# A change to a kernel

A Trainium2 kernel in Tile. Each change is traced through the code before it is run; then its result is given, and at the end why.

## The reference

~~~python
import math
import jax, jax.numpy as jnp
from jax import lax
import numpy as np
D_MODEL = 1024
BATCH = 1
SEQ = 512
DEPTH = 2
D_MIX = D_MODEL
D_A = D_MIX // 2
D_B = D_MIX - D_A
G_A = 8
DG_A = D_A // G_A
H_B = 8
DH_B = D_B // H_B
CHUNK = 128
Q_BLOCK = 128
PROJ_COLS = 2 * D_A + 3 * D_B
PEER_HEADS = 8
PEER_DK = 128
PEER_HALF = PEER_DK // 2
N_KEYS = 128
N_EXPERTS = N_KEYS * N_KEYS
PEER_TOPK = 16
PEER_TOK_BLOCK = 128
EPS = 1e-6
kernel_name = "hybrid_gmlp_stickbreak_peer_adaln"
def rms_norm(x, g):
    xf = x.astype(jnp.float32)
    y = xf * lax.rsqrt(jnp.mean(xf * xf, axis=-1, keepdims=True) + EPS)
    return (y * g.astype(jnp.float32)).astype(x.dtype)
def group_rms_norm(x, g, n_groups):
    shp = x.shape
    xg = x.reshape(shp[:-1] + (n_groups, shp[-1] // n_groups))
    xf = xg.astype(jnp.float32)
    y = xf * lax.rsqrt(jnp.mean(xf * xf, axis=-1, keepdims=True) + EPS)
    y = y.reshape(shp) * g.astype(jnp.float32)
    return y.astype(x.dtype)
def chunked_gmlp(u, v, w_s, b_s):
    B, T, _ = v.shape
    nc = T // CHUNK
    vg = v.reshape(B, nc, CHUNK, G_A, DG_A).astype(jnp.float32)
    mu = jnp.mean(vg, axis=-1, keepdims=True)
    var = jnp.mean(jnp.square(vg - mu), axis=-1, keepdims=True)
    vn = ((vg - mu) * lax.rsqrt(var + EPS)).astype(v.dtype)
    w_causal = jnp.tril(w_s)
    s = jnp.einsum("gts,bnsgd->bntgd", w_causal, vn)
    s = s + jnp.transpose(b_s)[None, None, :, :, None]
    return u * s.reshape(B, T, D_A)
def stick_breaking_attention(q, k, v):
    B, H, T, d = q.shape
    scale = 1.0 / math.sqrt(d)
    outs = []
    for i in range(T // Q_BLOCK):
        t0 = i * Q_BLOCK
        kend = t0 + Q_BLOCK
        qb = q[:, :, t0:kend]
        kb = k[:, :, :kend]
        vb = v[:, :, :kend]
        z = jnp.einsum("bhtd,bhsd->bhts", qb, kb).astype(jnp.float32) * scale
        t_idx = t0 + jnp.arange(Q_BLOCK)[:, None]
        s_idx = jnp.arange(kend)[None, :]
        mask = s_idx < t_idx
        log1m = jnp.where(mask, jax.nn.log_sigmoid(-z), 0.0)
        tail = lax.cumsum(log1m, axis=3, reverse=True) - log1m
        a = jnp.where(mask, jnp.exp(jax.nn.log_sigmoid(z) + tail), 0.0)
        outs.append(jnp.einsum("bhts,bhsd->bhtd", a.astype(v.dtype), vb))
    return jnp.concatenate(outs, axis=2)
def peer_layer(h, w_q, k1, k2, u_tab, v_tab):
    B, T, D = h.shape
    q = jnp.einsum("btd,dk->btk", h, w_q).reshape(B, T, PEER_HEADS, PEER_DK)
    q1, q2 = q[..., :PEER_HALF], q[..., PEER_HALF:]
    s1 = jnp.einsum("bthd,nd->bthn", q1, k1)
    s2 = jnp.einsum("bthd,nd->bthn", q2, k2)
    v1, i1 = lax.top_k(s1, PEER_TOPK)
    v2, i2 = lax.top_k(s2, PEER_TOPK)
    cand = (v1[..., :, None] + v2[..., None, :]).reshape(B, T, PEER_HEADS, PEER_TOPK * PEER_TOPK)
    cidx = (i1[..., :, None] * N_KEYS + i2[..., None, :]).reshape(B, T, PEER_HEADS, PEER_TOPK * PEER_TOPK)
    sc, pos = lax.top_k(cand, PEER_TOPK)
    eidx = jnp.take_along_axis(cidx, pos, axis=-1)
    g = jax.nn.softmax(sc.astype(jnp.float32), axis=-1).astype(h.dtype)
    n_blk = (B * T) // PEER_TOK_BLOCK
    HK = PEER_HEADS * PEER_TOPK
    h_blk = h.reshape(n_blk, PEER_TOK_BLOCK, D)
    idx_blk = eidx.reshape(n_blk, PEER_TOK_BLOCK, HK)
    g_blk = g.reshape(n_blk, PEER_TOK_BLOCK, HK)
    def eval_block(args):
        hb, ib, gb = args
        ue = jnp.take(u_tab, ib, axis=0)
        act = jax.nn.gelu(jnp.einsum("tkd,td->tk", ue, hb))
        ve = jnp.take(v_tab, ib, axis=0)
        return jnp.einsum("tk,tkd->td", gb * act, ve)
    y = lax.map(eval_block, (h_blk, idx_blk, g_blk))
    return y.reshape(B, T, D)
def setup_inputs(seed: int = 0) -> dict:
    key = jax.random.key(seed)
    ks = jax.random.split(key, 20)
    f = jnp.float32
    L = DEPTH
    x = jax.random.normal(ks[0], (BATCH, SEQ, D_MODEL), f)
    c = jax.random.normal(ks[1], (BATCH, D_MODEL), f)
    ada_w = jax.random.normal(ks[2], (L, D_MODEL, 6 * D_MODEL), f) * (0.5 * D_MODEL ** -0.5)
    ada_b = jax.random.normal(ks[3], (L, 6 * D_MODEL), f) * 0.02
    norm1_g = 1.0 + 0.02 * jax.random.normal(ks[4], (L, D_MODEL), f)
    norm2_g = 1.0 + 0.02 * jax.random.normal(ks[5], (L, D_MODEL), f)
    w_in = jax.random.normal(ks[6], (L, D_MODEL, PROJ_COLS), f) * D_MODEL ** -0.5
    sgu_w = jax.random.normal(ks[7], (L, G_A, CHUNK, CHUNK), f) * CHUNK ** -0.5
    sgu_b = 1.0 + 0.02 * jax.random.normal(ks[8], (L, G_A, CHUNK), f)
    out_norm_a = 1.0 + 0.02 * jax.random.normal(ks[9], (L, D_A), f)
    out_norm_b = 1.0 + 0.02 * jax.random.normal(ks[10], (L, D_B), f)
    w_out = jax.random.normal(ks[11], (L, D_MIX, D_MODEL), f) * D_MIX ** -0.5
    peer_wq = jax.random.normal(ks[12], (L, D_MODEL, PEER_HEADS * PEER_DK), f) * D_MODEL ** -0.5
    peer_k1 = jax.random.normal(ks[13], (L, N_KEYS, PEER_HALF), f) * PEER_HALF ** -0.5
    peer_k2 = jax.random.normal(ks[14], (L, N_KEYS, PEER_HALF), f) * PEER_HALF ** -0.5
    peer_u = jax.random.normal(ks[15], (L, N_EXPERTS, D_MODEL), f) * D_MODEL ** -0.5
    peer_v = jax.random.normal(ks[16], (L, N_EXPERTS, D_MODEL), f) * PEER_HEADS ** -0.5
    final_g = 1.0 + 0.02 * jax.random.normal(ks[17], (D_MODEL,), f)
    return {"x": x, "c": c, "ada_w": ada_w, "ada_b": ada_b, "norm1_g": norm1_g,
            "norm2_g": norm2_g, "w_in": w_in, "sgu_w": sgu_w, "sgu_b": sgu_b,
            "out_norm_a": out_norm_a, "out_norm_b": out_norm_b, "w_out": w_out,
            "peer_wq": peer_wq, "peer_k1": peer_k1, "peer_k2": peer_k2,
            "peer_u": peer_u, "peer_v": peer_v, "final_g": final_g}
def reference(x, c, ada_w, ada_b, norm1_g, norm2_g, w_in, sgu_w, sgu_b,
              out_norm_a, out_norm_b, w_out, peer_wq, peer_k1, peer_k2,
              peer_u, peer_v, final_g):
    B, T, D = x.shape
    c_act = jax.nn.silu(c)
    for l in range(DEPTH):
        mod = jnp.einsum("bd,de->be", c_act, ada_w[l]) + ada_b[l]
        sh1, sc1, gt1, sh2, sc2, gt2 = [m[:, None, :] for m in jnp.split(mod, 6, axis=-1)]
        h = rms_norm(x, norm1_g[l]) * (1.0 + sc1) + sh1
        proj = jnp.einsum("btd,dc->btc", h, w_in[l])
        u_a = jax.nn.gelu(proj[..., :D_A])
        v_a = jax.nn.gelu(proj[..., D_A:2 * D_A])
        q_b = proj[..., 2 * D_A:2 * D_A + D_B]
        k_b = proj[..., 2 * D_A + D_B:2 * D_A + 2 * D_B]
        v_b = proj[..., 2 * D_A + 2 * D_B:]
        y_a = chunked_gmlp(u_a, v_a, sgu_w[l], sgu_b[l])
        to_heads = lambda z: z.reshape(B, T, H_B, DH_B).transpose(0, 2, 1, 3)
        y_b = stick_breaking_attention(to_heads(q_b), to_heads(k_b), to_heads(v_b))
        y_b = y_b.transpose(0, 2, 1, 3).reshape(B, T, D_B)
        y_mix = jnp.concatenate([group_rms_norm(y_a, out_norm_a[l], G_A),
                                 group_rms_norm(y_b, out_norm_b[l], H_B)], axis=-1)
        x = x + gt1 * jnp.einsum("btc,cd->btd", y_mix, w_out[l])
        h2 = rms_norm(x, norm2_g[l]) * (1.0 + sc2) + sh2
        x = x + gt2 * peer_layer(h2, peer_wq[l], peer_k1[l], peer_k2[l], peer_u[l], peer_v[l])
    return rms_norm(x, final_g)
_drawn_inputs = setup_inputs
def setup_inputs(seed=0):
    import zlib
    import numpy as np
    out = dict(_drawn_inputs(seed))
    spreads = {}
    factors = {'norm1_g': 4.634,
     'norm2_g': 4.761,
     'sgu_b': 8.0,
     'out_norm_a': 6.804,
     'out_norm_b': 6.781,
     'final_g': 2.866}
    for name, (base, spread) in spreads.items():
        noise = np.random.default_rng([zlib.crc32(name.encode()), seed]).standard_normal(out[name].shape)
        drawn = base * np.exp(spread * noise) if base else spread * noise
        out[name] = __import__('jax').numpy.asarray(drawn.astype(out[name].dtype))
    for name, factor in factors.items():
        out[name] = (out[name] * factor).astype(out[name].dtype)
    return out
~~~

## The kernel

This version passes the check below. Parts that the changes do not touch are left out, as marked.

~~~python
from collections import deque
from contextlib import ExitStack
import concourse.bass as bass
import concourse.tile as tile
from concourse import mybir
from concourse._compat import with_exitstack
from concourse.masks import make_identity
F32 = mybir.dt.float32
F32R = mybir.dt.float32r
# ... lines 10 to 15 stand in the diff
PSUM = bass.MemoryType.PSUM
DRAM = bass.MemoryType.DRAM
P = 128
L = 2
NC = 8
T = 512
# ... lines 22 to 28 stand in the diff
STARTS = [sum(ROWS[:i]) for i in range(16)]
NCAND = sum(ROWS)
PROJ = ["va"] * 4 + ["u"] * 4 + ["vb"] * 4 + ["q", "k"] * 4
class Stream:
    def __init__(self, nc, raw, part, entries, dma_ahead, prep_ahead):
        self.nc, self.raw, self.part = nc, raw, part
        self.src, self.loaded, self.ready = deque(entries), deque(), deque()
        self.da, self.pa = dma_ahead, prep_ahead
    def _load(self):
        kind, ap = self.src.popleft()
        r = self.raw.tile([P, 1024], F32, tag="raw", name="raw")
        self.nc.sync.dma_start(r, ap)
        self.loaded.append((kind, r))
    def _prep(self):
        kind, r = self.loaded.popleft()
        pool = self.part[kind]
        hi = pool.tile([P, 1024], F32R, tag=f"{kind}hi", name=f"{kind}hi")
        lo = pool.tile([P, 1024], F32R, tag=f"{kind}lo", name=f"{kind}lo")
        self.nc.scalar.activation(hi, r, AF.Copy)
        self.nc.vector.tensor_sub(lo, r, hi.bitcast(F32))
        self.ready.append((hi, lo))
    def fill(self):
        while self.src and len(self.loaded) < self.da:
            self._load()
        while self.loaded and len(self.ready) < self.pa and self.loaded[0][0] in self.part:
# ... lines 54 to 56 left out
    def get(self):
        if not self.ready:
            if not self.loaded:
                self._load()
            self._prep()
        t = self.ready.popleft()
        self.fill()
        return t
@with_exitstack
def tile_trunk(ctx, tc, a, dbg=None):
    nc = tc.nc
    V, S, G, PE = nc.vector, nc.scalar, nc.gpsimd, nc.tensor
    def dump(name, t):
        if dbg is not None and name in dbg:
            nc.sync.dma_start(dbg[name], t)
    const = ctx.enter_context(tc.tile_pool(name="const", bufs=1))
    keep = ctx.enter_context(tc.tile_pool(name="keep", bufs=1))
    rawp = ctx.enter_context(tc.tile_pool(name="rawp", bufs=5))
    wp = ctx.enter_context(tc.tile_pool(name="wp", bufs=3))
    dram = ctx.enter_context(tc.tile_pool(name="dram", bufs=1, space=DRAM))
    ones = const.tile([P, P], F32, name="ones")
    G.memset(ones, 1.0)
    negones = const.tile([P, P], F32, name="negones")
    G.memset(negones, -1.0)
    negtri = const.tile([P, P], F32, name="negtri")
    G.affine_select(out=negtri, in_=negones, pattern=[[-1, P]], compare_op=ALU.is_ge, fill=0.0, base=0, channel_multiplier=1)
    blk = const.tile([P, P], F32, name="blk")
    G.memset(blk, 0.0)
    G.memset(blk[0:64, 0:64], 1.0)
    G.memset(blk[64:128, 64:128], 1.0)
    eps = const.tile([P, 1], F32, name="eps")
# ... lines 88 to 93 stand in the diff
    G.memset(hide, -1.0e30)
    G.affine_select(out=hide, in_=hide, pattern=[[-1, P]], compare_op=ALU.is_ge, fill=0.0, base=0, channel_multiplier=1)
    ioT = const.tile([P, NK, 16], F16, name="ioT")
    G.iota(ioT, pattern=[[1, NK], [0, 16]], base=0, channel_multiplier=0, allow_small_or_imprecise_dtypes=True)
    xT = keep.tile([P, NC, T], F32, name="xT")
    for c in range(NC):
        nc.scalar.dma_start(xT[:, c, :], a["xT"][:, c, :])
    gv = keep.tile([P, 5, NC], F32, name="gv")
    nc.gpsimd.dma_start(gv, a["gv"])
    ong = keep.tile([P, L, NC], F32, name="ong")
    nc.gpsimd.dma_start(ong, a["ong"])
    adab = keep.tile([P, L, 48], F32, name="adab")
    nc.gpsimd.dma_start(adab, a["ada_b"])
    ca = keep.tile([P, NC], F32, name="ca")
    nc.gpsimd.dma_start(ca, a["cT"])
    t1 = keep.tile([P, NC], F32, name="t1")
    S.activation(t1, ca, AF.Exp, scale=-1.0)
# ... lines 111 to 113 left out
    mod = [keep.tile([P, 48], F32, name=f"mod{l}") for l in range(L)]
    svec = [keep.tile([P, 2, NC], F32, name=f"svec{l}") for l in range(L)]
    hhi = keep.tile([P, NC, T], F32R, name="hhi")
    hlo = keep.tile([P, NC, T], F32R, name="hlo")
    hhi32 = hhi.bitcast(F32)
    def ada(l, s, adp, psum, tag):
        acc = adp.tile([P, 1024], F32, tag="acc", name="acc", bufs=1)
        for c in range(NC):
            r = adp.tile([P, 1024], F32, tag="adaw", name="adaw")
            nc.sync.dma_start(r, a["ada_w"][l, s, c])
            if c == 0:
                V.tensor_scalar_mul(acc, r, ca[:, 0:1])
            else:
                V.scalar_tensor_tensor(acc, r, ca[:, c : c + 1], acc, ALU.mult, ALU.add)
            yield 1.2
        ps = psum.tile([P, T], F32, tag=tag, name="adaps")
        for c in range(NC):
            PE.matmul(ps[:, c : c + 1], acc[:, c * P : (c + 1) * P], ones[:, 0:1], start=True, stop=True)
        V.tensor_add(mod[l][:, s * 8 : s * 8 + 8], ps[:, 0:8], adab[:, l, s * 8 : s * 8 + 8])
        if s in (1, 4):
            k = s // 3
            V.scalar_tensor_tensor(svec[l][:, k, :], mod[l][:, s * 8 : s * 8 + 8], 1.0, gv[:, 2 * k + l, :], ALU.add, ALU.mult)
        yield 0.3
    def run(gen):
        for _ in gen:
            pass
    def rstd_of(x3, tmp, psum, tag):
        ps = psum.tile([P, T], F32, tag=tag, name="ssq")
        for k in range(NC // 2):
            sq = [tmp.tile([P, T], F32, tag="sq", name="sq", bufs=4) for _ in range(2)]
            for j in range(2):
                S.activation(sq[j], x3[:, 2 * k + j, :], AF.Square)
            V.tensor_add(sq[0], sq[0], sq[1])
            PE.matmul(ps, ones, sq[0], start=(k == 0), stop=(k == NC // 2 - 1))
        ln = tmp.tile([P, T], F32, tag="rln", name="rln", bufs=1)
        S.activation(ln, ps, AF.Ln, scale=1.0 / 1024.0, bias=eps)
        r = tmp.tile([P, T], F32, tag="rstd", name="rstd", bufs=1)
        S.activation(r, ln, AF.Exp, scale=-0.5)
        return r
    def modulated(l, k, tmp, psum, tag):
        r = rstd_of(xT, tmp, psum, tag)
        for c in range(NC):
            h = tmp.tile([P, T], F32, tag="hpre", name="hpre", bufs=2)
            V.scalar_tensor_tensor(h, xT[:, c, :], svec[l][:, k, c : c + 1], r, ALU.mult, ALU.mult)
# ... lines 158 to 168 stand in the diff
            tmp = st.enter_context(tc.tile_pool(name="mxt", bufs=2))
            pj = st.enter_context(tc.tile_pool(name="pj", bufs=4, space=PSUM))
            pz = st.enter_context(tc.tile_pool(name="pz", bufs=3, space=PSUM))
            py = st.enter_context(tc.tile_pool(name="py", bufs=1, space=PSUM))
            if l == 0:
                adp = st.enter_context(tc.tile_pool(name="adp", bufs=2))
                run(ada(0, 0, adp, pj, "pj"))
                run(ada(0, 1, adp, pj, "pj"))
                rest = [ada(0, s, adp, pj, "pj") for s in (2, 3, 4, 5)]
            else:
                rest = []
            def some_ada(n):
                for _ in range(n):
                    while rest and next(rest[0], None) is None:
                        rest.pop(0)
            wT = mx.tile([P, 8, P], F32, name="wT")
            nc.gpsimd.dma_start(wT, a["sgu_w"][l])
            G.affine_select(out=wT, in_=wT, pattern=[[0, 8], [1, P]], compare_op=ALU.is_ge, fill=0.0, base=0, channel_multiplier=-1)
            bT = mx.tile([P, 4, P], F32, name="bT")
            nc.gpsimd.dma_start(bT, a["sgu_b"][l])
            modulated(l, 0, tmp, pj, "pj")
            if l == 0:
                dump("hhi", hhi32)
# ... lines 192 to 196 left out
            def natural(dst, func):
                ps = [pj.tile([P, T], F32, tag="pj", name="pnat") for _ in range(4)]
                for pr in range(4):
                    w = ws.get()
                    for cc in range(2):
                        c = 2 * pr + cc
                        ww = slice(cc * T, (cc + 1) * T)
                        for tb in range(4):
                            tt = slice(tb * P, (tb + 1) * P)
                            PE.matmul(ps[tb], hhi[:, c, tt], w[0][:, ww], start=(c == 0), stop=False)
                            PE.matmul(ps[tb], hhi[:, c, tt], w[1][:, ww], start=False, stop=False)
                            PE.matmul(ps[tb], hlo[:, c, tt], w[0][:, ww], start=False, stop=(c == 7))
                            if tb % 2 == 1:
                                yield
                for tb in range(4):
                    S.activation(dst[:, tb, :], ps[tb], func)
            def block(dst, func, scale=1.0):
                w = ws.get()
# ... lines 215 to 278 left out
            UN = [[(3, 0), (2, P)], [(1, 0)], [(0, 0)]]
            def attn(j, ypair):
                units = [(2 * j + e, u) for e in range(2) for u in range(3)]
                state = {}
                def s1(k):
                    h, u = units[k]
                    rows = slice(64 * (h % 2), 64 * (h % 2) + 64)
# ... lines 286 to 297 left out
                def s2(k):
                    h, u = units[k]
                    z, pt, n = state[k]
                    for i, o in UN[u]:
                        w = T - P * i
                        PE.matmul(z[:, o : o + w], negtri, pt[:, o : o + w], start=False, stop=(i == 3), skip_group_check=True)
                        later = [(k2, i2, o2) for k2 in range(k - u, k + 1) for i2, o2 in UN[units[k2][1]] if i2 > i]
                        for q, (k2, i2, o2) in enumerate(later):
                            w2 = T - P * i2
                            PE.matmul(z[:, o + w - w2 : o + w], negones, state[k2][1][:, o2 : o2 + w2], start=False, stop=(q == len(later) - 1), skip_group_check=True)
                    at = tmp.tile([P, T], F32, tag="at", name="at", bufs=3)
                    S.activation(at[:, :n], z[:, :n], AF.Exp)
                    state[k] = (at, pt, n)
                def s3(k):
                    h, u = units[k]
                    at = state[k][0]
                    rows = slice(64 * (h % 2), 64 * (h % 2) + 64)
                    for i, o in UN[u]:
                        PE.matmul(ypair[rows, i * P :], vb[:, i, h * 64 : (h + 1) * 64], at[:, o : o + T - P * i], start=(i == 3), stop=(i == 0), skip_group_check=True)
                for k in range(8):
# ... lines 318 to 323 left out
                    yield
            def weave(main, side, n):
                for _ in main:
                    for _ in range(n):
                        next(side, None)
                run(side)
            def side(j):
                yield from gmlp(j)
                if j < 3:
                    yield from qk(j + 1)
            for j in range(4):
                ypair = py.tile([P, T], F32, tag="y", name="ypair")
                weave(attn(j, ypair), side(j), 2)
                S.activation(y[:, 4 + j, :], ypair, AF.Copy)
                group_rms(4 + j)
                some_ada(4)
            some_ada(99)
            if l == 0:
                dump("y", y)
            for c in range(NC):
                split_y(c)
            for d in range(NC):
                w = ws.get()
                ps = pj.tile([P, T], F32, tag="pj", name="pout")
                for c in range(NC):
                    mm3(ps, w, c, c, c == 0, c == NC - 1)
# ... lines 350 to 367 stand in the diff
                modulated(l, 1, tmp, psA, "A")
                for h in range(H):
                    w = ws.get()
                    ps = psA.tile([P, T], F32, tag="A", name="pq")
                    for c in range(NC):
# ... lines 373 to 384 stand in the diff
                            v, ix, row = tv[:, tb, h, b, :], ti[:, tb, h, b, :], ss[:, r, :]
                            V.max(v[:, 0:8], row)
                            V.max_index(ix[:, 0:8], v[:, 0:8], row)
# ... lines 388 to 393 stand in the diff
            with ExitStack() as s2:
                cs = s2.enter_context(tc.tile_pool(name="cs", bufs=1))
                tmp = s2.enter_context(tc.tile_pool(name="ct", bufs=1))
                oh = s2.enter_context(tc.tile_pool(name="oh", bufs=2))
                stg = s2.enter_context(tc.tile_pool(name="stg", bufs=2))
                psG = s2.enter_context(tc.tile_pool(name="psG", bufs=3, space=PSUM))
                psT = s2.enter_context(tc.tile_pool(name="psT", bufs=2, space=PSUM))
                stE = cs.tile([P, 16, P], F16, name="stE")
                dsE = cs.tile([P, 16, P], F16, name="dsE")
                ioJ = cs.tile([P, 16, P], F16, name="ioJ")
                for i in range(16):
                    G.memset(stE[:, i, :], float(STARTS[i]))
                    G.memset(dsE[:, i, :], float(STARTS[i] - STARTS[i - 1]) if i else 0.0)
                    G.memset(ioJ[:, i, :], float(i))
                idx = [None] * 4
                def tree(t, out):
                    for n in (8, 4, 2):
                        V.tensor_tensor(t[:, 0:n, :], t[:, 0:n, :], t[:, n : 2 * n, :], op=ALU.add)
                    V.tensor_tensor(out, t[:, 0, :], t[:, 1, :], op=ALU.add)
                def route(tb):
                    i1 = cs.tile([P, 16, 8], F16, tag="i1", name="i1")
                    i2 = cs.tile([P, 16, 8], F16, tag="i2", name="i2")
                    V.tensor_copy(i1, ti[:, tb, :, 0, :].rearrange("p h i -> p i h"))
                    V.tensor_copy(i2, ti[:, tb, :, 1, :].rearrange("p h i -> p i h"))
# ... lines 418 to 420 left out
                    cand = tmp.tile([P, 8, NCAND], F32, tag="cand", name="cand")
                    for i in range(8):
                        n = ROWS[i]
                        V.tensor_tensor(cand[:, :, STARTS[i] : STARTS[i] + n], tv[:, tb, :, 1, 0:n], tv[:, tb, :, 0, i : i + 1].to_broadcast([P, 8, n]), op=ALU.add)
                    V.tensor_tensor(cand[:, :, STARTS[8] :], tv[:, tb, :, 0, 8:16], tv[:, tb, :, 1, 0:1].to_broadcast([P, 8, 8]), op=ALU.add)
                    yield 2.0
                    sc = tmp.tile([P, 8, 16], F32, tag="sc2", name="sc2")
                    ps = tmp.tile([P, 8, 16], U32, tag="pos", name="pos")
                    for h in range(H):
# ... lines 430 to 435 left out
                        yield 0.6
                    ex = tmp.tile([P, 8, 16], F32, tag="ex", name="ex")
                    V.tensor_tensor(ex, sc, sc[:, :, 0:1].to_broadcast([P, 8, 16]), op=ALU.subtract)
                    S.activation(ex, ex, AF.Exp)
                    pf = tmp.tile([P, 1, P], F16, tag="pf", name="pf")
                    V.tensor_copy(pf[:, 0, :], ps.rearrange("p h k -> p (h k)"))
                    pk = tmp.tile([P, 4, P], F16, tag="pk", name="pk", bufs=2)
                    ge = tmp.tile([P, 16, P], F16, tag="ge", name="ge")
                    V.tensor_tensor(ge, pf.to_broadcast([P, 16, P]), stE, op=ALU.is_ge)
                    yield 1.5
                    pr = tmp.tile([P, 16, P], F16, tag="pr", name="pr")
                    k4 = lambda t: t.rearrange("p i (h k) -> p i h k", h=8)
                    bc = lambda t: t.unsqueeze(3).to_broadcast([P, 16, 8, 16])
                    V.tensor_tensor(k4(pr), k4(ge), bc(d1), op=ALU.mult)
                    yield 2.2
                    tree(pr, pk[:, 0, :])
                    yield 1.3
                    V.tensor_tensor(ge, ge, dsE, op=ALU.mult)
                    bb = tmp.tile([P, 1, P], F16, tag="bb", name="bb")
                    tree(ge, bb[:, 0, :])
                    V.tensor_sub(bb, pf, bb)
                    yield 2.6
                    V.tensor_tensor(ge, bb.to_broadcast([P, 16, P]), ioJ, op=ALU.is_equal)
                    V.tensor_tensor(k4(pr), k4(ge), bc(i2), op=ALU.mult)
# ... lines 460 to 465 stand in the diff
                    V.tensor_tensor(ex, ex, sm.unsqueeze(2).to_broadcast([P, 8, 16]), op=ALU.mult)
# ... lines 467 to 472 stand in the diff
                        nc.sync.dma_start(dbg["pk"][tb], pk)
                    pt = psT.tile([P, 4, P], F32, tag="T", name="pt")
                    for k in range(4):
                        PE.matmul(pt[:, k, :], pk[:, k, :], ident, start=True, stop=True)
                    it = cs.tile([P, 4, P], F16, tag="it", name="it", bufs=2)
                    S.activation(it, pt, AF.Copy)
                    idx[tb] = it
                    yield 1.0
                def build(tb):
                    for q in range(4):
                        sg = stg.tile([P, NK, 32], F32, tag="sg", name="sg")
                        for e in range(2):
                            tt = slice(q * 32 + e * 16, q * 32 + e * 16 + 16)
                            bc = lambda k: idx[tb][:, k : k + 1, tt].to_broadcast([P, NK, 16])
                            o1 = oh.tile([P, NK, 16], F16, tag="o1", name="o1")
                            o2 = oh.tile([P, NK, 16], F16, tag="o2", name="o2", bufs=1)
                            gh = oh.tile([P, NK, 16], F16, tag="gh", name="gh")
                            gl = oh.tile([P, NK, 16], F16, tag="gl", name="gl")
                            V.tensor_tensor(o1, ioT, bc(0), op=ALU.is_equal)
                            V.tensor_tensor(o2, ioT, bc(1), op=ALU.is_equal)
                            yield 2.2
                            V.tensor_tensor(gh, o2, bc(2), op=ALU.mult)
                            V.tensor_tensor(gl, o2, bc(3), op=ALU.mult)
                            yield 2.2
                            for t4 in range(4):
                                pg = psG.tile([P, 4, NK], F32, tag="G", name="pg")
                                for j in range(4):
                                    t = 4 * t4 + j
                                    PE.matmul(pg[:, j, :], gh[:, :, t], o1[:, :, t], start=True, stop=False)
                                    PE.matmul(pg[:, j, :], gl[:, :, t], o1[:, :, t], start=False, stop=True)
                                S.activation(sg[:, :, e * 16 + 4 * t4 : e * 16 + 4 * t4 + 4], pg.rearrange("p t i -> p i t"), AF.Copy, scale=1.0 / GSC)
# ... lines 504 to 597 stand in the diff
    with ExitStack() as st:
        tmp = st.enter_context(tc.tile_pool(name="ft", bufs=2))
        ps = st.enter_context(tc.tile_pool(name="fps", bufs=2, space=PSUM))
        r = rstd_of(xT, tmp, ps, "A")
        for c in range(NC):
            o = tmp.tile([P, T], F32, tag="o", name="o", bufs=3)
            V.scalar_tensor_tensor(o, xT[:, c, :], gv[:, 4, c : c + 1], r, ALU.mult, ALU.mult)
            nc.sync.dma_start(a["out"][:, c, :], o)
def layout(x, c, ada_w, ada_b, norm1_g, norm2_g, w_in, sgu_w, sgu_b, out_norm_a, out_norm_b, w_out, peer_wq, peer_k1, peer_k2, peer_u, peer_v, final_g):
    import numpy as np
    A = lambda v: np.asarray(v)
    x, c, ada_w, ada_b, w_in, sgu_w, sgu_b, w_out, peer_wq = map(A, (x, c, ada_w, ada_b, w_in, sgu_w, sgu_b, w_out, peer_wq))
    cols = lambda v: A(v).reshape(NC, P).T
    r = {}
    r["xT"] = x[0].T.reshape(NC, P, T).transpose(1, 0, 2)
    r["cT"] = cols(c[0])
    r["gv"] = np.stack([cols(A(norm1_g)[0]), cols(A(norm1_g)[1]), cols(A(norm2_g)[0]), cols(A(norm2_g)[1]), cols(final_g)], axis=1)
    r["ong"] = np.stack([cols(np.concatenate([A(out_norm_a)[l], A(out_norm_b)[l]])) for l in range(L)], axis=1)
    r["ada_b"] = ada_b.reshape(L, 48, P).transpose(2, 0, 1)
    r["ada_w"] = ada_w.reshape(L, NC, P, 6, 1024).transpose(0, 3, 1, 2, 4)
    def blocks(w):
        n = w.shape[1] // P
        return w.reshape(NC, P, n, P).transpose(2, 1, 0, 3).reshape(n, P, 1024)
    def natural(w):
        return w.reshape(4, 2, P, T).transpose(0, 2, 1, 3).reshape(4, P, 1024)
    allw = []
    for l in range(L):
        w = w_in[l]
        q, k = blocks(w[:, 1024:1536]), blocks(w[:, 1536:2048])
        qk = np.stack([q, k], axis=1).reshape(8, P, 1024)
        allw.append(np.concatenate([natural(w[:, 512:1024]), blocks(w[:, 0:512]), natural(w[:, 2048:2560]), qk, blocks(w_out[l]), blocks(peer_wq[l])]))
    r["w_all"] = np.stack(allw)
    r["sgu_w"] = sgu_w.transpose(0, 3, 1, 2)
    r["sgu_b"] = np.repeat(sgu_b.reshape(L, 4, 2, P).transpose(0, 2, 1, 3), 64, axis=1)
# ... lines 632 to 638 stand in the diff
    from concourse.bass_utils import run_bass_kernel_spmd as _run
    arrays = layout(**inputs)
    nc = _bacc.Bacc("TRN2", target_bir_lowering=False, num_devices=1)
    aps = {k: nc.dram_tensor(f"in_{k}", v.shape, mybir.dt.from_np(v.dtype), kind="ExternalInput").ap() for k, v in arrays.items()}
    aps["out"] = nc.dram_tensor("out_y", (P, NC, T), F32, kind="ExternalOutput").ap()
    with tile.TileContext(nc) as tc:
        tile_trunk(tc, aps)
    r = _run(nc, [{f"in_{k}": v for k, v in arrays.items()}], core_ids=[0])
    y = r.results[0]["out_y"]
    return y.transpose(1, 0, 2).reshape(1024, T).T.reshape(1, T, 1024)
~~~

## The check

Each version is built for the chip and then run in the instruction-level simulator with its race detector on. The run must end, and the outputs must be finite and agree with the reference within bounds. A version can fail by a data race, a semaphore race, a deadlock, NaN or inf, wrong values, a read of memory that it has not written, or a refusal by the build. The simulator fills memory that was never written with NaN and refuses most reads of bytes that still belong to an earlier tile. Tile gives a tile its slot at its first write; tiles of one tag take their slots in the order in which the code first writes them, while other ready work may be reordered; a deadlock over slots is found when the kernel is built.

## Change 1, to the kernel above

~~~diff
--- before.py
+++ after.py
@@ -10,6 +10,7 @@
 F16 = mybir.dt.float16
 BF16 = mybir.dt.bfloat16
 U32 = mybir.dt.uint32
+I32 = mybir.dt.int32
 AF = mybir.ActivationFunctionType
 ALU = mybir.AluOpType
 AX = mybir.AxisListType
@@ -22,7 +23,8 @@
 H = 8
 NK = 128
 EPS = 1e-6
-PRE = 64
+PRE = 55
+TD = 384
 GSC = 8192.0
 NEG = -3.0e38
 ROWS = [16, 8, 5, 4, 3, 2, 2, 2] + [1] * 8
@@ -88,6 +90,8 @@
     G.memset(eps, EPS)
     ident = const.tile([P, P], F16, name="ident")
     make_identity(nc, ident)
+    ident32 = const.tile([P, P], F32, name="ident32")
+    make_identity(nc, ident32)
     identb = const.tile([P, P], BF16, name="identb")
     make_identity(nc, identb)
     hide = const.tile([P, P], BF16, name="hide")
@@ -158,11 +162,11 @@
             sh = mod[l][:, 24 * k + c : 24 * k + c + 1]
             S.activation(hhi[:, c, :], h, AF.Identity, bias=sh)
             V.scalar_tensor_tensor(hlo[:, c, :], h, sh, hhi32[:, c, :], ALU.add, ALU.subtract)
-    def mm3(ps, w, c, m, first, last):
+    def mm3(ps, w, c, m, first, last, n=T):
         sl = slice(c * P, (c + 1) * P)
-        PE.matmul(ps, w[0][:, sl], hhi[:, m, :], start=first, stop=False)
-        PE.matmul(ps, w[0][:, sl], hlo[:, m, :], start=False, stop=False)
-        PE.matmul(ps, w[1][:, sl], hhi[:, m, :], start=False, stop=last)
+        PE.matmul(ps, w[0][:, sl], hhi[:, m, :n], start=first, stop=False)
+        PE.matmul(ps, w[0][:, sl], hlo[:, m, :n], start=False, stop=False)
+        PE.matmul(ps, w[1][:, sl], hhi[:, m, :n], start=False, stop=last)
     def mixer(l, ws):
         with ExitStack() as st:
             mx = st.enter_context(tc.tile_pool(name="mx", bufs=1))
@@ -350,18 +354,47 @@
                 V.scalar_tensor_tensor(xT[:, d, :], ps, mod[l][:, 16 + d : 17 + d], xT[:, d, :], ALU.mult, ALU.add)
             if l == 0:
                 dump("x1", xT)
+    NEW = list(range(PRE, NK))
+    ORDER = []
+    for i in range(NK):
+        n_new = (i + 1) * len(NEW) // NK
+        k_new = sum(1 for b in ORDER if b >= PRE)
+        ORDER.append(NEW[k_new] if k_new < n_new else i - k_new)
     def peer(l, ws, part):
-        gd = [dram.tile([P, NK, 32], F32, name=f"gd{l}_{q}") for q in range(16)]
-        sp = dram.tile([PRE, P, T], F32, name=f"sp{l}")
-        with ExitStack() as st:
-            rk = st.enter_context(tc.tile_pool(name="rk", bufs=1))
+        gd = [dram.tile([P, NK, 32], F32, name=f"gd{l}_{q}") for q in range(TD // 32)]
+        sp = dram.tile([PRE, P, TD], F32, name=f"sp{l}")
+        with ExitStack() as outer:
+            rk = outer.enter_context(tc.tile_pool(name="rk", bufs=1))
+            hs = rk.tile([P, 1024], F32, name="hs")
+            eid = rk.tile([P, P], I32, name="eid")
+            gs = rk.tile([P, P], F32, name="gs")
+            with ExitStack() as st:
+                route_phase(l, ws, st, gd, sp, hs, eid, gs)
+            with ExitStack() as st:
+                dense_phase(l, ws, part, st, gd, sp, hs, eid, gs)
+        if l == 0:
+            dump("x2", xT)
+    def route_phase(l, ws, st, gd, sp, hs, eid, gs):
+            r1 = st.enter_context(tc.tile_pool(name="r1", bufs=1))
             psA = st.enter_context(tc.tile_pool(name="psA", bufs=2, space=PSUM))
-            tv = rk.tile([P, 4, 8, 2, 16], F32, name="tv")
-            ti = rk.tile([P, 4, 8, 2, 16], U32, name="ti")
-            kb = rk.tile([P, 256], F32, name="kb")
+            tv = r1.tile([P, 4, 8, 2, 16], F32, name="tv")
+            ti = r1.tile([P, 4, 8, 2, 16], U32, name="ti")
+            kb = r1.tile([P, 256], F32, name="kb")
             G.memset(kb, 0.0)
             nc.gpsimd.dma_start(kb[0:64, 0:P], a["k1T"][l])
             nc.gpsimd.dma_start(kb[64:128, P:256], a["k2T"][l])
+            prefilled = [0]
+            def prefill(pool):
+                b = prefilled[0]
+                prefilled[0] += 1
+                w = ws.get()
+                ps = psA.tile([P, T], F32, tag="A", name="pA")
+                for c in range(NC):
+                    mm3(ps[:, :TD], w, c, c, c == 0, c == NC - 1, TD)
+                    yield
+                ga = pool.tile([P, TD], F32, tag="ga", name="ga", bufs=3)
+                S.activation(ga, ps[:, :TD], AF.Gelu_apprx_tanh)
+                nc.scalar.dma_start(sp[b], ga)
             with ExitStack() as s1:
                 tmp = s1.enter_context(tc.tile_pool(name="rt", bufs=2))
                 psS = s1.enter_context(tc.tile_pool(name="psS", bufs=4, space=PSUM))
@@ -373,12 +406,12 @@
                         mm3(ps, w, c, c, c == 0, c == NC - 1)
                     qh = tmp.tile([P, T], F32, tag="qh", name="qh")
                     S.activation(qh, ps, AF.Copy)
-                    for t2 in range(2):
+                    for t2 in (1, 0):
                         sc = psS.tile([P, 2, 256], F32, tag="S", name="sc")
                         for j in range(2):
                             tb = 2 * t2 + j
                             PE.matmul(sc[:, j, :], qh[:, tb * P : (tb + 1) * P], kb, start=True, stop=True)
-                        ss = tmp.tile([P, 4, P], F32, tag="ss", name="ss", bufs=3)
+                        ss = tmp.tile([P, 4, P], F32, tag="ss", name="ss", bufs=4)
                         S.activation(ss, sc.rearrange("p a (b n) -> p (a b) n", b=2), AF.Copy)
                         for r in range(4):
                             tb, b = 2 * t2 + r // 2, r % 2
@@ -388,6 +421,16 @@
                             V.match_replace(row, v[:, 0:8], row, NEG)
                             V.max(v[:, 8:16], row)
                             V.max_index(ix[:, 8:16], v[:, 8:16], row)
+                    if h == 0:
+                        for half in range(2):
+                            ph = psS.tile([P, 4, P], F32, tag="S", name="ph")
+                            for c in range(4):
+                                m = 4 * half + c
+                                PE.matmul(ph[:, c, :], hhi32[:, m, TD:], ident32, start=True, stop=False)
+                                PE.matmul(ph[:, c, :], hlo.bitcast(F32)[:, m, TD:], ident32, start=False, stop=True)
+                            S.activation(hs[:, half * T : (half + 1) * T], ph, AF.Copy)
+                    if h % 2 == 1:
+                        run(prefill(tmp))
             if l == 0:
                 dump("tv", tv)
                 dump("ti", ti)
@@ -460,6 +503,8 @@
                     yield 3.3
                     tree(pr, pk[:, 1, :])
                     yield 1.3
+                    if tb == 3:
+                        V.scalar_tensor_tensor(eid, pk[:, 0, :], 128.0, pk[:, 1, :], ALU.mult, ALU.add)
                     sm = tmp.tile([P, 8], F32, tag="sm", name="sm")
                     V.tensor_reduce(sm, ex, axis=AX.X, op=ALU.add)
                     V.reciprocal(sm, sm)
@@ -467,6 +512,10 @@
                     if l == 0 and dbg is not None and "gx" in dbg:
                         nc.sync.dma_start(dbg["gx"][tb], ex)
                     exf = ex.rearrange("p h k -> p (h k)")
+                    if tb == 3:
+                        V.tensor_copy(gs, exf)
+                        yield 0.5
+                        return
                     V.tensor_scalar_mul(pk[:, 2, :], exf, GSC)
                     V.scalar_tensor_tensor(pk[:, 3, :], exf, GSC, pk[:, 2, :], ALU.mult, ALU.subtract)
                     if l == 0 and dbg is not None and "pk" in dbg:
@@ -504,94 +553,151 @@
                                 yield 0.0
                         nc.scalar.dma_start(gd[tb * 4 + q], sg)
                 def routing():
+                    yield from route(3)
                     yield from route(0)
-                    for tb in range(4):
-                        if tb < 3:
+                    for tb in range(3):
+                        if tb < 2:
                             yield from route(tb + 1)
                         yield from build(tb)
-                TOTAL = 4 * 24.0 + 32 * 4.4
+                TOTAL = 4 * 22.0 + 24 * 4.4
                 bg = routing()
-                spent = 0.0
-                for b in range(PRE):
-                    w = ws.get()
-                    ps = psA.tile([P, T], F32, tag="A", name="pA")
-                    for c in range(NC):
-                        mm3(ps, w, c, c, c == 0, c == NC - 1)
-                        if c % 2 == 1:
-                            want = TOTAL * (b + (c + 1) / 8) / PRE
-                            while spent < want:
-                                k = next(bg, None)
-                                if k is None:
-                                    break
-                                spent += k
-                    ga = tmp.tile([P, T], F32, tag="ga", name="ga", bufs=3)
-                    S.activation(ga, ps, AF.Gelu_apprx_tanh)
-                    nc.scalar.dma_start(sp[b], ga)
+                spent, first = 0.0, prefilled[0]
+                while prefilled[0] < PRE:
+                    for q, _ in enumerate(prefill(tmp)):
+                        want = TOTAL * (prefilled[0] - 1 - first + (q + 1) / 8) / (PRE - first)
+                        while spent < want:
+                            k = next(bg, None)
+                            if k is None:
+                                break
+                            spent += k
                 run(bg)
-        with ExitStack() as st:
-            vp = st.enter_context(tc.tile_pool(name="vp", bufs=4))
+    def dense_phase(l, ws, part, st, gd, sp, hs, eid, gs):
+            vp = st.enter_context(tc.tile_pool(name="vp", bufs=3))
             gp = st.enter_context(tc.tile_pool(name="gp", bufs=2))
             wk = st.enter_context(tc.tile_pool(name="wk", bufs=2))
-            pa = st.enter_context(tc.tile_pool(name="pa", bufs=3, space=PSUM))
-            pv = st.enter_context(tc.tile_pool(name="pv", bufs=4, space=PSUM))
+            rows = st.enter_context(tc.tile_pool(name="rows", bufs=5))
+            pa = st.enter_context(tc.tile_pool(name="pa", bufs=2, space=PSUM))
+            pv = st.enter_context(tc.tile_pool(name="pv", bufs=1, space=PSUM))
+            adp = st.enter_context(tc.tile_pool(name="adp2", bufs=2))
             part["v"] = vp
             ws.fill()
-            adp = st.enter_context(tc.tile_pool(name="adp2", bufs=2))
-            later = [ada(l + 1, s, adp, pa, "A") for s in range(6)] if l + 1 < L else []
-            def some_ada():
-                while later and next(later[0], None) is None:
-                    later.pop(0)
-            def ublock(g, j, gt):
-                b = 4 * g + j
+            ys = wk.tile([P, 1024], F32, name="ys", bufs=1)
+            dots = wk.tile([P, P], F32, name="dots", bufs=1)
+            wsp = wk.tile([P, P], F32, name="wsp", bufs=1)
+            junk = wk.tile([P, 1024], BF16, name="junk", bufs=1)
+            def gather(table, k):
+                r = rows.tile([P, 1024], F32, tag="rows", name="rows")
+                G.indirect_dma_start(out=r, out_offset=None, in_=table, in_offset=bass.IndirectOffsetOnAxis(ap=eid[:, k : k + 1], axis=0))
+                return r
+            def chosen():
+                NB = 4
+                n = P // NB
+                def u(k):
+                    r = gather(a[f"u{l}"], k)
+                    V.scalar_tensor_tensor(junk, r, 1.0, hs, ALU.mult, ALU.mult, accum_out=dots[:, k : k + 1])
+                def v(k):
+                    r = gather(a[f"v{l}"], k)
+                    if k == 0:
+                        V.tensor_scalar_mul(ys, r, wsp[:, 0:1])
+                    else:
+                        V.scalar_tensor_tensor(ys, r, wsp[:, k : k + 1], ys, ALU.mult, ALU.add)
+                for q in range(NB + 1):
+                    for j in range(n):
+                        if q < NB:
+                            u(q * n + j)
+                            yield 1.2
+                        if q > 0:
+                            v((q - 1) * n + j)
+                            yield 1.2
+                    if q < NB:
+                        sl = slice(q * n, (q + 1) * n)
+                        S.activation(wsp[:, sl], dots[:, sl], AF.Gelu_apprx_tanh)
+                        V.tensor_mul(wsp[:, sl], wsp[:, sl], gs[:, sl])
+            def background():
+                ch = chosen()
+                ad = [ada(l + 1, s, adp, pa, "A") for s in range(6)] if l + 1 < L else []
+                ad = (k for gen in ad for k in gen)
+                n = 0
+                for k in ch:
+                    yield k
+                    n += 1
+                    if n % 5 == 0:
+                        k2 = next(ad, None)
+                        if k2 is not None:
+                            yield k2
+                yield from ad
+            total = 256 * 1.2 + (48 * 1.2 + 1.8 if l + 1 < L else 0.0)
+            slots = NK + NK - PRE
+            bg = background()
+            prog = [0.0, 0.0]
+            def slot(f):
+                prog[0] += f
+                while prog[1] < total * prog[0] / slots:
+                    k = next(bg, None)
+                    if k is None:
+                        break
+                    prog[1] += k
+            gts = {}
+            def weights(b):
+                g, j = b // 4, b % 4
+                if (g, b < PRE) not in gts:
+                    gt = gp.tile([P, TD // 32, 4, 32], F32, tag="gp" if b < PRE else "gn", name="gt")
+                    for q in range(TD // 32):
+                        nc.sync.dma_start(gt[:, q], gd[q][:, 4 * g : 4 * g + 4, :])
+                    gts[g, b < PRE] = gt
+                ga = wk.tile([P, TD], F32, tag="ga", name="gar", bufs=3)
                 if b < PRE:
-                    ga = wk.tile([P, T], F32, tag="ga", name="gar", bufs=3)
                     nc.sync.dma_start(ga, sp[b])
                 else:
                     w = ws.get()
                     ps = pa.tile([P, T], F32, tag="A", name="pA2")
                     for c in range(NC):
-                        mm3(ps, w, c, c, c == 0, c == NC - 1)
-                    ga = wk.tile([P, T], F32, tag="ga", name="ga2", bufs=3)
-                    S.activation(ga, ps, AF.Gelu_apprx_tanh)
-                V.tensor_mul(ga.rearrange("p (q t) -> p q t", q=16), ga.rearrange("p (q t) -> p q t", q=16), gt[:, :, j, :])
-                whi = wk.tile([P, T], F32R, tag="whi", name="whi", bufs=8)
-                wlo = wk.tile([P, T], F32R, tag="wlo", name="wlo", bufs=8)
+                        mm3(ps[:, :TD], w, c, c, c == 0, c == NC - 1, TD)
+                        if c % 4 == 3:
+                            slot(0.5)
+                    S.activation(ga, ps[:, :TD], AF.Gelu_apprx_tanh)
+                g3 = ga.rearrange("p (q t) -> p q t", t=32)
+                V.tensor_mul(g3, g3, gts[g, b < PRE][:, :, j, :])
+                whi = wk.tile([P, TD], F32R, tag="whi", name="whi", bufs=3)
+                wlo = wk.tile([P, TD], F32R, tag="wlo", name="wlo", bufs=3)
                 S.activation(whi, ga, AF.Copy)
                 V.tensor_sub(wlo, ga, whi.bitcast(F32))
                 return whi, wlo
-            def vgroup(wt, vt):
-                for d in range(NC):
-                    ps = pv.tile([P, T], F32, tag="Y", name="pY")
-                    sl = slice(d * P, (d + 1) * P)
-                    for e in range(4):
-                        PE.matmul(ps, vt[e][0][:, sl], wt[e][0], start=(e == 0), stop=False)
-                        PE.matmul(ps, vt[e][0][:, sl], wt[e][1], start=False, stop=False)
-                        PE.matmul(ps, vt[e][1][:, sl], wt[e][0], start=False, stop=(e == 3))
-                    V.scalar_tensor_tensor(xT[:, d, :], ps, mod[l][:, 40 + d : 41 + d], xT[:, d, :], ALU.mult, ALU.add)
-                    some_ada()
-            prev = None
-            for g in range(NK // 4):
-                gt = gp.tile([P, 16, 4, 32], F32, tag="gt", name="gt")
-                for q in range(16):
-                    nc.sync.dma_start(gt[:, q], gd[q][:, 4 * g : 4 * g + 4, :])
-                cur = [ublock(g, j, gt) for j in range(4)]
-                if prev is not None:
-                    vgroup(prev, [ws.get() for _ in range(4)])
-                prev = cur
-            vgroup(prev, [ws.get() for _ in range(4)])
-            for gen in later:
-                run(gen)
+            yp = [[pv.tile([P, T], F32, name=f"y{tb}{e}") for e in range(2)] for tb in range(TD // P)]
+            nxt = weights(ORDER[0])
+            for i in range(NK):
+                cur = nxt
+                if i + 1 < NK:
+                    nxt = weights(ORDER[i + 1])
+                vt = ws.get()
+                for tb in range(TD // P):
+                    tt = slice(tb * P, (tb + 1) * P)
+                    for wq, vq in ((0, 0), (0, 1), (1, 0)):
+                        for e in range(2):
+                            PE.matmul(yp[tb][e], cur[wq][:, tt], vt[vq][:, e * T : (e + 1) * T], start=(i == 0 and wq + vq == 0), stop=(i == NK - 1 and wq == 1))
+                slot(1.0)
+            run(bg)
+            yn = []
+            for tb in range(TD // P):
+                y = rows.tile([P, 1024], F32, tag="rows", name="yn")
+                for e in range(2):
+                    S.activation(y[:, e * T : (e + 1) * T], yp[tb][e], AF.Copy)
+                yn.append(y)
+            yn.append(ys)
+            for c in range(NC):
+                ps = pa.tile([P, T], F32, tag="A", name="pT")
+                for tb in range(4):
+                    PE.matmul(ps[:, tb * P : (tb + 1) * P], yn[tb][:, c * P : (c + 1) * P], ident32, start=True, stop=True)
+                V.scalar_tensor_tensor(xT[:, c, :], ps, mod[l][:, 40 + c : 41 + c], xT[:, c, :], ALU.mult, ALU.add)
             del part["v"]
-        if l == 0:
-            dump("x2", xT)
     for l in range(L):
         part = {"w": wp}
         entries = [("w", a["w_all"][l, k]) for k in range(36)] + [("w", a["ut"][l, b]) for b in range(PRE)]
-        for g in range(NK // 4 + 1):
-            if g < NK // 4 and 4 * g >= PRE:
-                entries += [("w", a["ut"][l, b]) for b in range(4 * g, 4 * g + 4)]
-            if g > 0:
-                entries += [("v", a["v"][l, b]) for b in range(4 * g - 4, 4 * g)]
+        for i in range(NK + 1):
+            if i < NK and ORDER[i] >= PRE:
+                entries.append(("w", a["ut"][l, ORDER[i]]))
+            if i > 0:
+                entries.append(("v", a[f"v{l}"][ORDER[i - 1] * P : (ORDER[i - 1] + 1) * P, :]))
         ws = Stream(nc, rawp, part, entries, 4, 2)
         mixer(l, ws)
         peer(l, ws, part)
@@ -632,7 +738,9 @@
     r["k1T"] = A(peer_k1).transpose(0, 2, 1)
     r["k2T"] = A(peer_k2).transpose(0, 2, 1)
     r["ut"] = A(peer_u).reshape(L, NK, NK, NC, P).transpose(0, 1, 4, 3, 2).reshape(L, NK, P, 1024)
-    r["v"] = A(peer_v).reshape(L, NK, NK, 1024)
+    for l in range(L):
+        r[f"u{l}"] = A(peer_u)[l]
+        r[f"v{l}"] = A(peer_v)[l]
     return {k: np.ascontiguousarray(v) for k, v in r.items()}
 def kernel(**inputs):
     import concourse.bacc as _bacc
~~~

### Trace

1. Hunks in order.
 - Header: `I32`, `PRE` 64→55, `TD = 384`.
 - `ident32` is added to const, and `mm3` gains `n`.
 - `ORDER` interleaves blocks below and above `PRE`. `gd` shrinks from 16 to 12 tiles and `sp` to `TD` columns. A `rk` pool now holds `hs`, `eid`, `gs`, while `tv`, `ti`, `kb` move to `r1`.
 - `prefill(pool)` is a generator that calls `ws.get()`, uses tag "A", and writes `ga` and `sp[b]`.
 - The query loop takes `t2 in (1, 0)`, raises `ss` bufs to 4, builds `hs` at h == 0, and calls `run(prefill(tmp))` at odd h.
 - `route(3)` stops early with `eid` and `gs`. `routing` goes 3, 0, 1, 2, and the prefill loop is driven by `prefilled[0]`.
 - The dense phase is rewritten: row gathers, `yp` in six PSUM tiles, `weights(b)`, and a final transpose.
 - `entries` is rebuilt for the dense part. `layout` emits `u0`, `u1`, `v0`, `v1`.

2. PSUM banks, for hunks that alter PSUM pools. A `[P, T]` F32 tile is 2048 bytes, one bank.
 - First half of the route phase: psA 2 + psS 4 = 6.
 - Second half: psA 2 + psG 3 + psT 2 = 7.
 - Dense: pa 2 + six names `y00`..`y21` at bufs=1 = 8.
 All fit in 8.

3. SBUF in the dense phase, in bytes.
 - const: 2048 + 32 + 256 + 512 + 256 + 256 + 4096 = 7456.
 - keep: 3 × 16384 + 1184 = 50336. rawp 20480, wp 24576, rk 5120.
 - vp 3 × 8192 = 24576. gp 2 tags × 2 × 6144 = 24576.
 - wk 7168 + 3 × 4608 = 20992. rows 20480. adp2 12288.
 The sum is 210880. The Trainium skill's SBUF page gives about 208 KiB usable, so about 2000 remain.

4. SBUF in the second half of the route phase.
 - Base with rk 5120 and r1 9216: 117184.
 - cs: 12288 + 512 + `it` 2048, plus `d1`, which stands in left-out lines (256 if shaped like `i1`) = 15104.
 - ct: about 18528 with `ga` at 3 × 1536. oh 28672. stg 32768.
 The sum is about 212256, against about 212800. The printed lines fit, with little margin; the unseen lines keep this open.

5. `mm3(ps[:, :TD], w, c, c, ..., TD)`: the output is `[P, 384]` and the moving operand `hhi[:, m, :384]`. The shapes agree, inside one bank.

6. `hs`: is it fully written? For half 0, `m` runs 0..3; for half 1, 4..7. `hhi32[:, m, TD:]` is 128 tokens, transposed by `ident32` into `ph[:, c, :]`. Each column group closes with `stop=True` before the next opens, so clearing the bits of the bank loses no open partial sum. The two `S.activation` writes cover columns 0..511 and 512..1023, before any gather uses `hs`.

7. `prefill` inside the query loop is the new consumer on the weight stream, so what does `ws.get()` hand it? The stream is a FIFO: `_load` does `self.src.popleft()`, `_prep` does `self.loaded.popleft()`, `get` does `self.ready.popleft()`. No key is passed; only position decides.
 The entry list is `[("w", a["w_all"][l, k]) for k in range(36)] + [("w", a["ut"][l, b]) for b in range(PRE)]`. In `layout`, `w_all` concatenates 4 + 4 + 4 + 8 projection blocks, 8 of `w_out`, then 8 of `peer_wq`. Thus 20..27 are `w_out` and 28..35 are the query weights of heads 0..7. The mixer's projection gets are partly left out, but the unchanged order gave query head 0 entry 28 in the version that passes.

8. The loop by hand, with the call order at each h.
 - h=0: `w = ws.get()` takes entry 28, head 0. Correct.
 - h=1: entry 29, head 1. Correct. Then `run(prefill(tmp))` takes entry 30, which is the head-2 query block, yet b is 0 and the result goes to `sp[0]`.
 - h=2 takes 31 (head 3). h=3 takes 32 (head 4), and prefill b=1 takes 33 (head 5).
 - h=4 takes 34 (head 6). h=5 takes 35 (head 7), and prefill b=2 takes `ut[0]`.
 - h=6 takes `ut[1]`. h=7 takes `ut[2]`, and prefill b=3 takes `ut[3]`.
 - From b=4 the stream is aligned again with `ut[4]`.
 Counts balance (8 + 55 gets), so nothing runs dry or hangs; only the identities are wrong.

9. Could the diff's entry list have moved the `ut` entries between the query blocks? The first line of `entries` is context, unchanged; only the dense part after it is altered. `fill` has left-out lines (54 to 56), but its conditions test kind and lengths, and all these entries are of kind "w"; `get` pops in order. Nothing printed closes the suspicion.

10. Consequence. Heads 2 to 7 form `qh` from another head's weights or from expert columns. Their top keys in `tv` and `ti` then select other experts with other softmax weights. `sp[0]` and `sp[1]` hold gelu of queries instead of `h·u` for expert blocks 0 and 1, and `sp[2]` holds block 0. All values stay finite; `max_index` still gives 0..127, so `eid` stays within 16384 rows and the gather in bounds. Every token's PEER output in both layers changes far beyond rounding.

11. Dense-phase order. `ORDER[0]` is 0 since 73 // 128 = 0; the last trip has `n_new` = 73. `weights(ORDER[i + 1])` precedes `vt = ws.get()`, and the entries put `ut` of `ORDER[i]` before `v` of `ORDER[i - 1]`. These agree. With vp at 3, one held plus two ready fit.

12. Accumulation in `yp`: `start` holds only at i=0 with (0,0), once per bank; `stop` falls at i=127 with wq=1, the last of each chain. Each tile owns a bank.

13. "A" slots while `slot(0.5)` runs between the matmuls of `pA2`: about 1.8 units per slot, with one `ada` step per five gather steps, so at most one `adaps` tile arises within a block. Two buffers suffice, and no cycle appears.

14. `eid` is an I32 write from F16 indices (128·i1 + i2 ≤ 16383, exact in fp32). `gs`, `dots`, `wsp` and `ys` are each written before use: `k == 0` initialises `ys`, and each quarter of `wsp` is written before its `v`. `accum_out` goes to F32 `dots`, with only `junk` in BF16.

15. Forecast. The fault met on every schedule is the weight stream out of step from h=1 on: finite, wrong numbers. The other possibility is a refusal for space in the route phase, where the printed lines leave several hundred bytes. No ordering or unwritten-read fault was found. The run is expected to end with outputs that disagree with the reference.

Verdict before the run: it gives wrong values (chance of passing: 4 in 100).

### Result

The version gave wrong values.

~~~text
output 0 (1, 512, 1024): relative error 3.174e-01 (under 2e-2 is asked for); farthest at (0, 477, 25): 15.33209228515625 for -0.08274899423122406
~~~

## Trying a fix

Steps 7 and 8 found this fault; `output 0`, relative error 3.174e-01 against 2e-2, is its finite wrong result. The repair must supply each `ut` block where `run(prefill(tmp))` pops it. Reordering `entries` does this and keeps the prefills inside the query loop.

~~~diff
--- before.py
+++ after.py
@@ -693,5 +693,10 @@
     for l in range(L):
         part = {"w": wp}
-        entries = [("w", a["w_all"][l, k]) for k in range(36)] + [("w", a["ut"][l, b]) for b in range(PRE)]
+        entries = [("w", a["w_all"][l, k]) for k in range(28)]
+        for h in range(H):
+            entries.append(("w", a["w_all"][l, 28 + h]))
+            if h % 2 == 1:
+                entries.append(("w", a["ut"][l, h // 2]))
+        entries += [("w", a["ut"][l, b]) for b in range(H // 2, PRE)]
         for i in range(NK + 1):
             if i < NK and ORDER[i] >= PRE:
~~~

After heads 1, 3, 5 and 7 the stream now holds `ut` blocks 0 to 3, and blocks 4 to 54 follow the queries. The total stays 91 entries of kind "w", so tiles, slots and space are unchanged. The dense entries match their gets. The remaining risk is a second numerical fault in the gathered path for the last 128 tokens, which the wrong routing could have hidden; the printed indices and transposes agree. Chance of passing: 91 in 100.

The patched version passed the check.

The pass confirms that the reordered `entries` matches the gets and that no second fault which the check can report stood behind it; the patched version was not run on a chip. The patch cures the fault and gives up nothing: the early prefills stay in the query loop. The forecast's "The total stays 91 entries of kind "w"" counts only those before the dense part, which adds 73 `ut` entries per layer.

## Why change 1 failed

The rule comes from the code: `Stream` is a FIFO without keys, so the order of `entries` must equal the order of the `ws.get()` calls. Before the change all prefills ran after the eight heads, and the same line was in order. The binding of weights to uses is fixed while the program is built, so a chip would compute from the same wrong blocks.

The trace in hindsight. Step 8 decided it, resting on step 7: eight heads and four early prefills were walked against the stream, and the passing run bears the pairing out. The sums in steps 2, 3, 4 and 13 hold on recount. Step 4 rested partly on left-out lines (`d1`, for one), and steps 7 and 9 on those of `fill` and of the mixer's gets. The first result settles the space doubt of steps 4 and 15, since the version was built and ran to its outputs. It names no weight block; the patched version, which alters only the order of `entries`, ties the wrong values to that order.

To carry over. When a change alters the order in which a positional FIFO is filled or consumed, list the producer's entries and the consumer's gets side by side, call by call; equal totals can hide a shift that stays finite.
